# A change to a kernel

A Trainium2 kernel in Tile for eight cores. Each change is traced through the code before it is run; then its result is given, and at the end why.

## The inputs

From the reference program:

~~~python
D_MODEL = 1024
BATCH = 1
SEQ = 512
DEPTH = 1
D_ATTN = 512
HEAD_DIM = 64
N_ATTN_HEADS = D_ATTN // HEAD_DIM
D_CONV = D_MODEL - D_ATTN
N_CONV_GROUPS = D_CONV // 64
CONV_WIDTH = 3
Q_BLOCK = 128
D_IN_PROJ = 3 * D_ATTN + 3 * D_CONV
N_GROUPS = 4
EXPERTS_PER_GROUP = 8
N_EXPERTS = N_GROUPS * EXPERTS_PER_GROUP
TOP_K_IN_GROUP = 2
D_EXPERT = 256
DEEPNORM_ALPHA = (2.0 * DEPTH) ** 0.25
DEEPNORM_BETA = (8.0 * DEPTH) ** -0.25
N_ADA = 6
LN_EPS = 1e-5
kernel_name = "hybrid_stickbreak_shortconv_hmoe_deepnorm_adaln"
_drawn_inputs = setup_float32
def setup_float32(seed: int = 0) -> dict:
    key = jax.random.key(0)
    ks = jax.random.split(key, 20)
    f32 = jnp.float32
    d = D_MODEL
    x = jax.random.normal(ks[0], (BATCH, SEQ, d), f32)
    c = jax.random.normal(ks[1], (BATCH, d), f32)
    w_ada = jax.random.normal(ks[2], (DEPTH, d, N_ADA * d), f32) * (0.1 * d ** -0.5)
    ada_noise = 0.01 * jax.random.normal(ks[3], (DEPTH, N_ADA, d), f32)
    gate_bias = jnp.array([0.0, 0.0, 1.0, 0.0, 0.0, 1.0], f32)[None, :, None]
    b_ada = (ada_noise + gate_bias).reshape(DEPTH, N_ADA * d)
    w_in = jax.random.normal(ks[4], (DEPTH, d, D_IN_PROJ), f32) * d ** -0.5
    conv_w = jax.random.normal(ks[5], (DEPTH, CONV_WIDTH, D_CONV), f32) * CONV_WIDTH ** -0.5
    w_out = jax.random.normal(ks[6], (DEPTH, d, d), f32) * (d ** -0.5 * DEEPNORM_BETA)
    ln1_g = 1.0 + 0.01 * jax.random.normal(ks[7], (DEPTH, d), f32)
    ln1_b = 0.01 * jax.random.normal(ks[8], (DEPTH, d), f32)
    w_router_group = jax.random.normal(ks[9], (DEPTH, d, N_GROUPS), f32) * d ** -0.5
    b_router_group = 0.01 * jax.random.normal(ks[10], (DEPTH, N_GROUPS), f32)
    w_router_expert = jax.random.normal(ks[11], (DEPTH, d, N_EXPERTS), f32) * d ** -0.5
    b_router_expert = 0.01 * jax.random.normal(ks[12], (DEPTH, N_EXPERTS), f32)
    w_gate = jax.random.normal(ks[13], (DEPTH, N_EXPERTS, d, D_EXPERT), f32) * d ** -0.5
    w_up = jax.random.normal(ks[14], (DEPTH, N_EXPERTS, d, D_EXPERT), f32) * d ** -0.5
    w_down = jax.random.normal(ks[15], (DEPTH, N_EXPERTS, D_EXPERT, d), f32) \
        * (D_EXPERT ** -0.5 * DEEPNORM_BETA)
    ln2_g = 1.0 + 0.01 * jax.random.normal(ks[16], (DEPTH, d), f32)
    ln2_b = 0.01 * jax.random.normal(ks[17], (DEPTH, d), f32)
    return {"x": x, "c": c, "w_ada": w_ada, "b_ada": b_ada, "w_in": w_in,
            "conv_w": conv_w, "w_out": w_out, "ln1_g": ln1_g, "ln1_b": ln1_b,
            "w_router_group": w_router_group, "b_router_group": b_router_group,
            "w_router_expert": w_router_expert, "b_router_expert": b_router_expert,
            "w_gate": w_gate, "w_up": w_up, "w_down": w_down,
            "ln2_g": ln2_g, "ln2_b": ln2_b}
def setup_float32(seed=0):
    import zlib
    import numpy as np
    out = dict(_drawn_inputs(seed))
    spreads = {}
    factors = {'ln1_g': 4.21,
     'ln1_b': 4.394,
     'b_router_group': 8.0,
     'b_router_expert': 7.73,
     'ln2_g': 5.714,
     'ln2_b': 5.744}
    for name, (base, spread) in spreads.items():
        noise = np.random.default_rng([zlib.crc32(name.encode()), seed]).standard_normal(out[name].shape)
        drawn = base * np.exp(spread * noise) if base else spread * noise
        out[name] = __import__('jax').numpy.asarray(drawn.astype(out[name].dtype))
    for name, factor in factors.items():
        out[name] = (out[name] * factor).astype(out[name].dtype)
    return out
def setup_inputs():
    return {k: jnp.asarray(v).astype(jnp.bfloat16) for k, v in setup_float32(0).items()}
~~~

## The kernel

This version passes the check below.

~~~python
import concourse.bass as bass
from concourse import mybir
ACT = mybir.ActivationFunctionType
ALU = mybir.AluOpType
AX = mybir.AxisListType
ENG = mybir.EngineType
BF = mybir.dt.bfloat16
F32 = mybir.dt.float32
I32 = mybir.dt.int32
U32 = mybir.dt.uint32
GROUPS = [list(range(8))]
ALPHA = 2.0 ** 0.25
EPS = 1e-5
SCALE = 64 ** -0.5
NEG = -1e30
def input_shard_spec():
    e8 = ("core_a", "core_b", "hbm")
    return {
        "w_ada": (None, e8, None),
        "c": (None, e8),
        "conv_w": (None, None, e8),
        "w_router_group": (None, e8, None),
        "w_router_expert": (None, e8, None),
        "w_gate": (None, e8, None, None),
        "w_up": (None, e8, None, None),
        "w_down": (None, e8, None, None),
    }
def kernel(tc, ins, outs):
    nc = tc.nc
    out = outs[0][0]
    with tc.sbuf_pool(name="sb", bufs=1) as sb, tc.psum_pool(name="ps", bufs=1) as pp:
        with tc.manual_schedule(engines={ENG.PE, ENG.DVE, ENG.Activation, ENG.SP}):
            _body(tc, nc, ins, out, sb, pp)
def _body(tc, nc, ins, out, sb, pp):
    def T(name, shape, dt=F32, tag=None):
        return sb.tile(shape, dt, name=name, tag=tag or name)
    def P(bank, name, shape, dt=F32):
        return pp.tile(shape, dt, name=name, tag="b%d" % bank)
    def coll(dst, sems=1):
        return tc.collective(replica_groups=GROUPS, shared_outs=[dst], sems=sems)
    def send(cc, dst, src, k=0, **kw):
        inc = cc.remote_dma_broadcast_einops(dst, src, remote_sem=cc.sems[k], **kw)
        cc.wait_inc(cc.sems[k], inc, acquire=[dst])
    mm = nc.tensor.matmul
    tr = nc.tensor.transpose
    V, A, G = nc.vector, nc.scalar, nc.gpsimd
    sync_dep = mybir.DependencyInfo(mybir.DependencyClass.Sync, mybir.DependencyReason.DATA)
    chain = []
    def load(dst, src, depth=4):
        d = nc.sync.dma_start(out=dst, in_=src)
        if depth and len(chain) >= depth:
            tc.add_manual_dep(d.ins, chain[-depth].ins.name, sync_dep, reason="load pacing")
        chain.append(d)
        return d
    dum = T("dum", [128, 1])
    G.memset(dum[:], 0.0)
    A.activation(dum[:], dum[:], ACT.Sigmoid)
    ccol = T("ccol", [128, 1], BF)
    nc.sync.dma_start(out=ccol[:], in_=ins["c"].rearrange("o p -> p o"))
    wada1 = T("wada1", [128, 2048], BF)
    nc.sync.dma_start(out=wada1[:], in_=ins["w_ada"][0, :, 0:2048])
    brow = T("brow", [48, 128], BF)
    nc.sync.dma_start(out=brow[:], in_=ins["b_ada"].rearrange("o (n p) -> (o n) p", p=128))
    ap1 = T("ap1", [128, 34])
    ap1b = ap1[:].bitcast(BF)
    nc.sync.dma_start(out=ap1b[:, 32:64], in_=ins["w_router_expert"][0])
    nc.sync.dma_start(out=ap1b[:, 64:68], in_=ins["w_router_group"][0])
    xa = T("xa", [128, 4, 1024], BF)
    xv = ins["x"][0].rearrange("(a p) d -> p a d", p=128)
    for a in range(4):
        nc.scalar.dma_start(out=xa[:, a], in_=xv[:, a])
    pid = nc.sync.partition_id()
    win = T("win", [128, 8, 6, 64], BF)
    winv = ins["w_in"][0].rearrange("(k p) (s c) -> p k s c", p=128, s=6)
    lrow = T("lrow", [32, 128], BF)
    cwt = T("cwt", [128, 3], BF)
    rb = T("rb", [1, 36], BF)
    small = [(lrow[8 * n:8 * n + 8, :], ins[nm].rearrange("o (n p) -> (o n) p", p=128)) for n, nm in enumerate(("ln1_g", "ln1_b", "ln2_g", "ln2_b"))]
    small += [(cwt[64:128, :], ins["conv_w"].rearrange("o k c -> c (o k)")),
              (rb[:, 0:32], ins["b_router_expert"][:, :]), (rb[:, 32:36], ins["b_router_group"][:, :])]
    small = small[4:5] + small[0:4] + small[5:7]
    for s, ws in enumerate((0, 1, 2, 4, 3, 5)):
        nc.sync.dma_start(out=win[:, :, s, :], in_=winv[:, :, ws, bass.ds(pid * 64, 64)])
        if s >= 3:
            nc.sync.dma_start(out=small[s - 3][0], in_=small[s - 3][1])
    wada2 = T("wada2", [128, 4096], BF)
    for n in range(4):
        load(wada2[:, n * 1024:(n + 1) * 1024], ins["w_ada"][0, :, 2048 + n * 1024:2048 + (n + 1) * 1024])
        nc.sync.dma_start(out=small[3 + n][0], in_=small[3 + n][1])
    xo = T("xo", [128, 512], BF)
    for h in range(2):
        load(xo[h * 64:(h + 1) * 64, :], ins["x"][0, bass.ds(pid * 64, 64), h * 512:(h + 1) * 512])
    wout = T("wout", [128, 8, 1024], BF)
    wov = ins["w_out"][0].rearrange("(s k p) n -> s p k n", s=2, p=64)
    for k in range(4):
        for s in range(2):
            load(wout[s * 64:(s + 1) * 64, 2 * k:2 * k + 2], wov[s, :, 2 * k:2 * k + 2])
    wg = T("wg", [128, 4, 8, 256], BF)
    wu = T("wu", [128, 4, 8, 256], BF)
    wd = T("wd", [128, 4, 2, 1024], BF)
    for e in range(4):
        for t, nm in ((wg, "w_gate"), (wu, "w_up")):
            for hh in range(2):
                load(t[:, e, 4 * hh:4 * hh + 4], ins[nm][0, e].rearrange("(k p) f -> p k f", p=128)[:, 4 * hh:4 * hh + 4])
    for hf in range(2):
        for e in range(4):
            load(wd[:, e, :, hf * 512:(hf + 1) * 512], ins["w_down"][0, e].rearrange("(f p) n -> p f n", p=128)[:, :, hf * 512:(hf + 1) * 512])
    idb = T("idb", [128, 128], BF)
    G.memset(idb[:], 1.0)
    G.affine_select(out=idb[:], in_=idb[:], pattern=[[-1, 128]], compare_op=ALU.is_equal, fill=0.0, base=0, channel_multiplier=1)
    negm = T("negm", [128, 128], BF)
    G.memset(negm[:], 0.0)
    G.affine_select(out=negm[:], in_=negm[:], pattern=[[-1, 128]], compare_op=ALU.is_gt, fill=-1e9, base=0, channel_multiplier=1)
    tri = T("tri", [128, 128], BF)
    G.memset(tri[:], 1.0)
    G.affine_select(out=tri[:], in_=tri[:], pattern=[[1, 128]], compare_op=ALU.is_gt, fill=0.0, base=0, channel_multiplier=-1)
    ones = T("ones", [128, 128], BF)
    G.memset(ones[:], 1.0)
    onef = T("onef", [128, 64])
    G.memset(onef[:], 1.0)
    mhalf = T("mhalf", [128, 1])
    G.memset(mhalf[:], -0.5)
    iota32 = T("iota32", [64, 32])
    G.iota(iota32[:], pattern=[[1, 32]], base=0, channel_multiplier=0, allow_small_or_imprecise_dtypes=True)
    iota64 = T("iota64", [128, 64])
    G.iota(iota64[:], pattern=[[1, 64]], base=1, channel_multiplier=0, allow_small_or_imprecise_dtypes=True)
    ip = T("ip", [128, 1], I32)
    G.iota(ip[:], pattern=[[0, 1]], base=0, channel_multiplier=1)
    selv = T("selv", [128, 2, 32])
    G.iota(selv[:], pattern=[[-16, 2], [1, 32]], base=0, channel_multiplier=0, allow_small_or_imprecise_dtypes=True)
    lg = T("lg", [64, 40])
    G.memset(lg[:, 36:40], NEG)
    u = T("u", [128, 514], BF)
    G.memset(u[64:128, 0:2], 0.0)
    pr = []
    for i in range(4):
        L = (i + 1) * 128
        t = T("pr%d" % i, [128, L + 1])
        G.memset(t[:, L:L + 1], 1.0)
        pr.append(t)
    idf2 = T("idf2", [128, 256])
    idf = idf2[:, 0:128]
    V.tensor_copy(idf2[:, 0:128], idb[:])
    V.tensor_copy(idf2[:, 128:256], idb[:])
    ipm = T("ipm", [128, 1], I32)
    V.tensor_scalar(ipm[:], ip[:], 15, None, ALU.bitwise_and)
    sel = T("sel", [128, 2, 32], BF)
    V.tensor_scalar(sel[:], selv[:], ipm[:], None, ALU.is_equal)
    csg = T("csg", [128, 1])
    A.activation(csg[:], ccol[:], ACT.Sigmoid)
    cs = T("cs", [128, 1], BF)
    V.tensor_tensor(out=cs[:], in0=ccol[:], in1=csg[:], op=ALU.mult)
    ag1 = T("ag1", [128, 8, 34])
    with coll(ag1[:]) as cc:
        pa1 = P(7, "pa1", [128, 16])
        for n in range(16):
            mm(pa1[:, n:n + 1], lhsT=wada1[:, n * 128:(n + 1) * 128], rhs=cs[:], start=True, stop=True)
        V.tensor_copy(ap1[:, 0:16], pa1[:])
        pbc = P(6, "pbc", [128, 48], BF)
        tr(pbc[:], brow[:], idb[0:48, 0:48])
        bcol = T("bcol", [128, 48])
        V.tensor_copy(bcol[:], pbc[:])
        send(cc, ag1[:], ap1[:], repeat="R p f -> S p R f")
    xT = [P(q, "xT%d" % q, [128, 2, 512], BF) for q in range(4)]
    for a in range(4):
        for k in range(8):
            tr(xT[k // 2][:, k % 2, a * 128:(a + 1) * 128], xa[:, a, k * 128:(k + 1) * 128], idb[:])
    ad1 = T("ad1", [128, 16])
    V.tensor_reduce(out=ad1[:], in_=ag1[:, :, 0:16].rearrange("p r n -> p n r"), axis=AX.X, op=ALU.add)
    V.tensor_tensor(out=ad1[:], in0=ad1[:], in1=bcol[:, 0:16], op=ALU.add)
    sc1 = T("sc1", [128, 8])
    V.tensor_scalar(sc1[:], ad1[:, 8:16], 1.0, None, ALU.add)
    hT = T("hT", [128, 8, 512], BF)
    for k in range(8):
        src = xT[k // 2][:, k % 2, :]
        if k in (0, 2, 4, 5, 7):
            V.tensor_scalar(hT[:, k], src, sc1[:, k:k + 1], ad1[:, k:k + 1], ALU.mult, ALU.add)
        else:
            A.activation(hT[:, k], src, ACT.Identity, bias=ad1[:, k:k + 1], scale=sc1[:, k:k + 1])
    cat = T("cat", [128, 512], BF)
    catG = T("catG", [128, 8, 64], BF)
    ag2 = T("ag2", [128, 8, 32])
    ap2 = T("ap2", [128, 32])
    pm = [P(4 + m, "pm%d" % m, [128, 512]) for m in range(3)]
    def proj(m, ks):
        for k in ks:
            mm(pm[m][:], lhsT=win[:, k, 2 * m:2 * m + 2, :].rearrange("p s c -> p (s c)"), rhs=hT[:, k], start=(k == 0), stop=(k == 7))
    proj(0, range(8))
    qT = T("qT", [64, 512], BF)
    kT = T("kT", [64, 512], BF)
    A.copy(qT[:], pm[0][0:64, :])
    V.tensor_copy(kT[:], pm[0][64:128, :])
    proj(1, range(4))
    z = {}
    for i in (3, 2, 1, 0):
        L = (i + 1) * 128
        t = P(i, "z%d" % i, [128, L])
        mm(t[:], lhsT=qT[:, i * 128:(i + 1) * 128], rhs=kT[:, 0:L], start=True, stop=False, skip_group_check=True)
        mm(t[:, i * 128:L], lhsT=idb[:], rhs=negm[:], start=False, stop=True, skip_group_check=True)
        z[i] = t
    proj(1, range(4, 8))
    proj(2, range(8))
    st, sg, at = {}, {}, {}
    for i in (3, 2, 1, 0):
        L = (i + 1) * 128
        st[i] = T("st%d" % i, [128, L])
        sg[i] = T("sg%d" % i, [128, L])
        at[i] = T("at%d" % i, [128, L], BF)
        A.activation(st[i][:], z[i][:], ACT.Sigmoid, scale=-SCALE)
    for i in (3, 2, 1, 0):
        A.activation(sg[i][:], z[i][:], ACT.Sigmoid, scale=SCALE)
    vc = T("vc", [128, 512], BF)
    A.copy(vc[:], pm[1][:])
    cb = T("cb", [128, 512])
    A.copy(cb[64:128], pm[2][0:64, :])
    def scan(i):
        L = (i + 1) * 128
        V.tensor_tensor_scan(pr[i][:, 0:L][:, ::-1], st[i][:, ::-1], onef[:, 0:1].to_broadcast([128, L]), 1.0, ALU.mult, ALU.mult)
    def amul(i, e):
        e.tensor_tensor(out=at[i][:], in0=sg[i][:], in1=pr[i][:, 1:(i + 1) * 128 + 1], op=ALU.mult)
    scan(3)
    amul(3, G)
    scan(2)
    amul(2, G)
    scan(1)
    scan(0)
    amul(1, V)
    pv = P(7, "pv", [128, 4, 64], BF)
    for j in range(4):
        tr(pv[:, j], vc[0:64, j * 128:(j + 1) * 128], idb[0:64, 0:64])
    v = T("v", [128, 4, 64], BF)
    amul(0, V)
    V.tensor_copy(v[:], pv[:])
    V.tensor_tensor(out=u[64:128, 2:514], in0=pm[2][64:128, :], in1=vc[64:128, :], op=ALU.mult)
    cwf = T("cwf", [128, 3])
    G.tensor_copy(cwf[64:128], cwt[64:128])
    dg = T("dg", [128, 3, 64], BF)
    for k in range(3):
        G.tensor_scalar(dg[64:128, k], idb[64:128, 64:128], cwf[64:128, k:k + 1], None, ALU.mult)
    po = P(5, "po", [64, 512])
    def attn(i):
        pt = P(i, "pt%d" % i, [128, i + 1, 128], BF)
        for j in range(i + 1):
            tr(pt[:, j], at[i][:, j * 128:(j + 1) * 128], idb[:])
        aT = T("aT%d" % i, [128, i + 1, 128], BF)
        A.copy(aT[:], pt[:])
        return aT
    def av(i, aT):
        for j in range(i + 1):
            mm(po[:, i * 128:(i + 1) * 128], lhsT=v[:, j], rhs=aT[:, j], start=(j == 0), stop=(j == i))
    with coll(ag2[:]) as cc:
        pa2 = P(6, "pa2", [128, 32])
        a3 = attn(3)
        a2 = attn(2)
        a1 = attn(1)
        a0 = attn(0)
        for n in range(32):
            mm(pa2[:, n:n + 1], lhsT=wada2[:, n * 128:(n + 1) * 128], rhs=cs[:], start=True, stop=True)
        V.tensor_copy(ap2[:], pa2[:])
        send(cc, ag2[:], ap2[:], repeat="R p f -> S p R f")
    with coll(catG[:]) as cc:
        av(3, a3)
        av(2, a2)
        pcv = P(4, "pcv", [128, 512])
        for k in range(3):
            mm(pcv[64:128], lhsT=dg[64:128, k], rhs=u[64:128, k:k + 512], start=(k == 0), stop=(k == 2))
        V.tensor_tensor(out=cat[64:128], in0=pcv[64:128], in1=cb[64:128], op=ALU.mult)
        av(1, a1)
        av(0, a0)
        A.copy(cat[0:64], po[:])
        send(cc, catG[:], cat[:], rearrange="R p (S t) -> S p R t")
    plc = P(7, "plc", [128, 32], BF)
    tr(plc[:], lrow[:], idb[0:32, 0:32])
    lcol = T("lcol", [128, 32])
    V.tensor_copy(lcol[:], plc[:])
    ad2 = T("ad2", [128, 32])
    V.tensor_reduce(out=ad2[:], in_=ag2[:].rearrange("p r n -> p n r"), axis=AX.X, op=ALU.add)
    V.tensor_tensor(out=ad2[:], in0=ad2[:], in1=bcol[:, 16:48], op=ALU.add)
    cols = T("cols", [128, 4, 8])
    V.tensor_copy(cols[:, 0], ad2[:, 0:8])
    V.tensor_copy(cols[:, 1], ad2[:, 24:32])
    V.tensor_scalar(cols[:, 2:4].rearrange("p a b -> p (a b)"), lcol[:, 0:16], ALPHA, None, ALU.mult)
    chi = T("chi", [128, 6, 8], BF)
    V.tensor_copy(chi[:, 0:4], cols[:])
    V.tensor_copy(chi[:, 4:6].rearrange("p a b -> p (a b)"), lcol[:, 16:32])
    clo = T("clo", [128, 4, 8], BF)
    V.tensor_tensor(out=clo[:], in0=cols[:], in1=chi[:, 0:4], op=ALU.subtract)
    def row(w, bank, eng, np_=2):
        m, nb_ = 128 // np_, 8 // np_
        r = P(bank, "prow%d" % w, [128, nb_ * 128])
        for j in range(nb_):
            for h in range(np_):
                o = r[h * m:(h + 1) * m, j * 128:(j + 1) * 128]
                n = h * nb_ + j
                tp = (0, h * m)
                mm(o, lhsT=chi[:, w, n:n + 1].to_broadcast([128, m]), rhs=idb[:], start=True, stop=(w >= 4), tile_position=tp)
                if w < 4:
                    mm(o, lhsT=clo[:, w, n:n + 1].to_broadcast([128, m]), rhs=idb[:], start=False, stop=True, tile_position=tp)
        t = T("row%d" % w, [128, nb_ * 128])
        (A.copy if eng is A else V.tensor_copy)(t[:], r[:])
        return t
    gate1r = row(0, 0, A)
    gb = T("gb", [128, 2, 8])
    V.scalar_tensor_tensor(gb[:, 0], ad2[:, 16:24], 1.0, lcol[:, 0:8], ALU.add, ALU.mult)
    V.scalar_tensor_tensor(gb[:, 1], ad2[:, 16:24], 1.0, lcol[:, 8:16], ALU.add, ALU.mult)
    V.tensor_tensor(out=gb[:, 1], in0=gb[:, 1], in1=ad2[:, 8:16], op=ALU.add)
    ng2 = T("ng2", [128, 8])
    V.tensor_scalar(ng2[:], gb[:, 0], -1.0, None, ALU.mult)
    wrf = T("wrf", [128, 8, 36])
    V.tensor_copy(wrf[:], ag1[:].bitcast(BF)[:, :, 32:68])
    wrg = T("wrg", [128, 8, 36])
    V.tensor_tensor(out=wrg[:], in0=wrf[:], in1=ng2[:].unsqueeze(2).to_broadcast([128, 8, 36]), op=ALU.mult)
    rbf = T("rbf", [1, 36])
    V.tensor_copy(rbf[:], rb[:])
    def rstd(mv, nm):
        rs = T("rs" + nm, [128, 1])
        ve = T("ve" + nm, [128, 1])
        V.tensor_scalar(ve[:], mv[:, 1:2], EPS, None, ALU.add)
        G.tensor_tensor(out=rs[:], in0=ve[:], in1=mhalf[:], op=ALU.pow)
        return rs
    H = T("H", [128, 8, 512], BF)
    nb = T("nb", [128, 512], BF)
    with coll(H[:]) as cc:
        pmx = [P(4 + c, "pmx%d" % c, [128, 256]) for c in range(2)]
        for k in range(8):
            for c in range(2):
                for h in range(2):
                    mm(pmx[c][h * 64:(h + 1) * 64], lhsT=catG[:, k], rhs=wout[:, k, h * 512 + c * 256:h * 512 + (c + 1) * 256], start=(k == 0), stop=(k == 7))
        pbi = P(1, "pbi", [64, 36])
        mm(pbi[:], lhsT=onef[0:1, 0:64], rhs=rbf[:], start=True, stop=False)
        for n in range(8):
            mm(pbi[:], lhsT=gb[:, 1, n:n + 1].to_broadcast([128, 64]), rhs=wrf[:, n], start=False, stop=(n == 7))
        pcw = P(2, "pcw", [64, 36])
        for n in range(8):
            mm(pcw[:], lhsT=onef[:], rhs=wrg[:, n], start=(n == 0), stop=(n == 7))
        bib = T("bib", [64, 36])
        A.copy(bib[:], pbi[:])
        cwb = T("cwb", [64, 36])
        A.copy(cwb[:], pcw[:])
        y1 = T("y1", [128, 512])
        st61 = T("st61", [128, 2, 6])
        pnT = P(6, "pnT", [128, 4, 128])
        for c in range(2):
            cs_ = slice(c * 256, (c + 1) * 256)
            V.tensor_tensor(out=y1[:, cs_], in0=pmx[c][:], in1=gate1r[:, cs_], op=ALU.mult)
            V.scalar_tensor_tensor(y1[:, cs_], xo[:, cs_], ALPHA, y1[:, cs_], ALU.mult, ALU.add)
            V.bn_stats(st61[:, c], y1[:, cs_])
        for j in range(2):
            tr(pnT[:, j], y1[:, j * 128:(j + 1) * 128], idf)
        pst = P(3, "pst1", [128, 24])
        sf = st61[:].rearrange("p c s -> p (c s)")
        mm(pst[:, 0:12], lhsT=idf, rhs=sf, start=True, stop=True)
        mm(pst[:, 12:24], lhsT=idf2[:, 64:192], rhs=sf, start=True, stop=True)
        for j in range(2, 4):
            tr(pnT[:, j], y1[:, j * 128:(j + 1) * 128], idf)
        nT = T("nT", [128, 4, 128])
        A.copy(nT[:], pnT[:])
        mv1 = T("mv1", [128, 2])
        V.bn_aggr(mv1[:], pst[:])
        rs1 = rstd(mv1, "1")
        V.tensor_scalar(nb[:], y1[:], mv1[:, 0:1], rs1[:], ALU.subtract, ALU.mult)
        send(cc, H[:], nb[:], repeat="R (q p) f -> S (R p) q f", sizes={"p": 16})
    cw = T("cw", [128, 4, 4])
    comb = T("comb", [64, 32])
    with coll(cw[:]) as cc:
        plg = P(7, "plg", [64, 36])
        for h in range(2):
            for j in range(4):
                mm(plg[:], lhsT=nT[:, j, h * 64:(h + 1) * 64], rhs=wrg[:, h * 4 + j], start=(h == 0 and j == 0), stop=(h == 1 and j == 3))
        t1 = T("t1", [64, 36])
        V.scalar_tensor_tensor(t1[:], cwb[:], mv1[0:64, 0:1], plg[:], ALU.mult, ALU.subtract)
        V.scalar_tensor_tensor(lg[:, 0:36], t1[:], rs1[0:64], bib[:], ALU.mult, ALU.add)
        gm = T("gm", [64, 8])
        V.max(gm[:], lg[:, 32:40])
        gi = T("gi", [64, 8], U32)
        V.max_index(gi[:], gm[:], lg[:, 32:40])
        sn = T("sn", [64, 4])
        A.activation(sn[:], lg[:, 32:36], ACT.Sigmoid, bias=gm[:, 0:1], scale=-1.0)
        pen = T("pen", [64, 4])
        V.tensor_scalar(pen[:], iota32[:, 0:4], gi[:, 0:1], NEG, ALU.not_equal, ALU.mult)
        elm = T("elm", [64, 4, 8])
        V.tensor_tensor(out=elm[:], in0=lg[:, 0:32].rearrange("p (g e) -> p g e", g=4), in1=pen[:].unsqueeze(2).to_broadcast([64, 4, 8]), op=ALU.add)
        elf = elm[:].rearrange("p g e -> p (g e)")
        tm = T("tm", [64, 8])
        V.max(tm[:], elf)
        dd = T("dd", [64, 2])
        V.tensor_tensor(out=dd[:], in0=tm[:, 0:2], in1=tm[:, 0:2][:, ::-1], op=ALU.subtract)
        sp = T("sp", [64, 2])
        A.activation(sp[:], dd[:], ACT.Sigmoid)
        V.reciprocal(sn[:], sn[:])
        ti = T("ti", [64, 8], U32)
        V.max_index(ti[:], tm[:], elf)
        gs = T("gs", [64, 1])
        V.tensor_reduce(out=gs[:], in_=sn[:], axis=AX.X, op=ALU.add)
        V.tensor_scalar(gs[:], gs[:], -4.0, None, ALU.add)
        V.reciprocal(gs[:], gs[:])
        w2 = T("w2", [64, 2])
        V.tensor_scalar(w2[:], sp[:], gs[:], None, ALU.mult)
        c0 = T("c0", [64, 32])
        V.scalar_tensor_tensor(c0[:], iota32[:], ti[:, 0:1], w2[:, 0:1].to_broadcast([64, 32]), ALU.is_equal, ALU.mult)
        c1 = T("c1", [64, 32])
        V.scalar_tensor_tensor(c1[:], iota32[:], ti[:, 1:2], w2[:, 1:2].to_broadcast([64, 32]), ALU.is_equal, ALU.mult)
        V.tensor_tensor(out=comb[:], in0=c0[:], in1=c1[:], op=ALU.add)
        send(cc, cw[:], comb[:], rearrange="R (a p) (S e) -> S (R p) a e", sizes={"p": 16, "e": 4})
    g1r = row(2, 3, A)
    b1r = row(3, 5, A)
    g2r = row(4, 0, A, np_=4)
    b2r = row(5, 3, A, np_=4)
    gate2r = T("gate2r", [128, 2, 512])
    for h in range(2):
        r = P(1 + h, "prg%d" % h, [128, 512])
        for j in range(4):
            o = r[:, j * 128:(j + 1) * 128]
            n = h * 4 + j
            mm(o, lhsT=chi[:, 1, n:n + 1].to_broadcast([128, 128]), rhs=idb[:], start=True, stop=False)
            mm(o, lhsT=clo[:, 1, n:n + 1].to_broadcast([128, 128]), rhs=idb[:], start=False, stop=True)
        A.copy(gate2r[:, h], r[:])
    nbias = T("nbias", [128, 1])
    V.scalar_tensor_tensor(nbias[:], mv1[:, 0:1], -1.0, rs1[:], ALU.mult, ALU.mult)
    n1 = T("n1", [128, 512])
    A.activation(n1[:], y1[:], ACT.Identity, bias=nbias[:], scale=rs1[:])
    yr = T("yr", [128, 2, 4, 512], BF)
    yp = T("yp", [128, 2, 4, 512], BF, tag="hT")
    with tc.collective(replica_groups=GROUPS, shared_outs=[yr[:]], sems=3) as cc:
        mk = T("mk", [128, 4, 4], BF)
        V.tensor_scalar(mk[:].rearrange("p a e -> p (a e)"), cw[:].rearrange("p a e -> p (a e)"), 0.0, None, ALU.not_equal)
        ppos = P(7, "ppos", [128, 4, 4])
        mm(ppos[:], lhsT=tri[:], rhs=mk[:], start=True, stop=False, skip_group_check=True)
        for a in range(3):
            for b in range(a + 1, 4):
                mm(ppos[:, b], lhsT=ones[:], rhs=mk[:, a], start=False, stop=(a == 2), skip_group_check=True)
        posm = T("posm", [128, 4, 4])
        V.scalar_tensor_tensor(posm[:], ppos[:], 1.0, mk[:], ALU.add, ALU.mult)
        oh = T("oh", [128, 4, 4, 64], BF)
        ow = T("ow", [128, 4, 4, 64], BF)
        for a in range(4):
            V.tensor_tensor(out=oh[:, a], in0=iota64[:].unsqueeze(1).to_broadcast([128, 4, 64]), in1=posm[:, a].unsqueeze(2).to_broadcast([128, 4, 64]), op=ALU.is_equal)
        hg = T("hg", [128, 8, 256], BF, tag="wada1")
        pow_ = None
        for q in range(4):
            pg = P(q, "pg%d" % q, [128, 2, 256])
            for kk in range(2):
                d = q * 2 + kk
                h, j = d // 4, d % 4
                for a in range(4):
                    mm(pg[:, kk], lhsT=H[:, h * 4 + a, j * 128:(j + 1) * 128], rhs=oh[:, a].rearrange("p e s -> p (e s)"), start=(a == 0), stop=(a == 3))
            d = q * 2
            A.activation(hg[:, d], pg[:, 0], ACT.Identity, bias=gb[:, 1, d:d + 1], scale=gb[:, 0, d:d + 1])
            d += 1
            V.tensor_scalar(hg[:, d], pg[:, 1], gb[:, 0, d:d + 1], gb[:, 1, d:d + 1], ALU.mult, ALU.add)
        for a in range(4):
            V.tensor_tensor(out=ow[:, a], in0=oh[:, a], in1=cw[:, a].unsqueeze(2).to_broadcast([128, 4, 64]), op=ALU.mult)
        ys = T("ys", [128, 2, 1024], BF)
        hid = []
        for pr_ in range(2):
            pgu = P(5 + pr_, "pgu%d" % pr_, [128, 2, 2, 2, 64])
            for ee in range(2):
                e = pr_ * 2 + ee
                for gu, w in ((0, wg), (1, wu)):
                    for f in range(2):
                        for k in range(8):
                            mm(pgu[:, gu, ee, f], lhsT=w[:, e, k, f * 128:(f + 1) * 128], rhs=hg[:, k, e * 64:(e + 1) * 64], start=(k == 0), stop=(k == 7))
            sgt = T("sgt%d" % pr_, [128, 256])
            gv = pgu[:, 0].rearrange("p e f s -> p (e f s)")
            uv = pgu[:, 1].rearrange("p e f s -> p (e f s)")
            A.activation(sgt[:], gv, ACT.Sigmoid)
            V.tensor_tensor(out=sgt[:], in0=gv, in1=sgt[:], op=ALU.mult)
            hd = T("hid%d" % pr_, [128, 2, 2, 64], BF)
            V.tensor_tensor(out=hd[:].rearrange("p e f s -> p (e f s)"), in0=uv, in1=sgt[:], op=ALU.mult)
            hid.append(hd)
            if pr_ == 0:
                pow_ = P(4, "pow", [128, 4, 2, 128], BF)
                for a in range(4):
                    for q in range(2):
                        tr(pow_[:, a, q], ow[:, a, 2 * q:2 * q + 2].rearrange("p e s -> p (e s)"), idb[:])
                owT = T("owT", [128, 4, 2, 128], BF)
                A.copy(owT[:], pow_[:])
                x1 = T("x1", [128, 512])
                V.tensor_tensor(out=x1[:], in0=n1[:], in1=g1r[:], op=ALU.mult)
                V.tensor_tensor(out=x1[:], in0=x1[:], in1=b1r[:], op=ALU.add)
        pz = [P(6 + t, "pz%d" % t, [128, 256]) for t in range(2)]
        for t in range(2):
            for q in range(4):
                h = q // 2
                mm(pz[t][q * 32:(q + 1) * 32], lhsT=idf2[h * 64:(h + 1) * 64, h * 64 + t * 32:h * 64 + t * 32 + 32],
                   rhs=x1[h * 64:(h + 1) * 64, (q % 2) * 256:(q % 2 + 1) * 256], start=True, stop=False, tile_position=(h * 64, q * 32), skip_group_check=True)
        def add(t, hf):
            for a in range(2):
                for q in (2 * hf, 2 * hf + 1):
                    mm(pz[t][q * 32:(q + 1) * 32], lhsT=sel[:, a], rhs=yr[:, hf, 2 * t + a, (q % 2) * 256:(q % 2 + 1) * 256],
                       start=False, stop=(a == 1), tile_position=(0, q * 32), skip_group_check=True)
        for hf in range(2):
            for pr_ in range(2):
                pd = P(4 + pr_, "pd%d%d" % (pr_, hf), [128, 512])
                for f in range(2):
                    for ee in range(2):
                        mm(pd[ee * 64:(ee + 1) * 64], lhsT=hid[pr_][:, ee, f], rhs=wd[:, pr_ * 2 + ee, f, hf * 512:(hf + 1) * 512], start=(f == 0), stop=(f == 1))
                V.tensor_tensor(out=ys[:, pr_, hf * 512:(hf + 1) * 512], in0=pd[:], in1=gate2r[:, hf], op=ALU.mult)
            for a in range(4):
                py = P(a, "py%d%d" % (hf, a), [128, 512])
                for pr_ in range(2):
                    mm(py[:], lhsT=owT[:, a, pr_], rhs=ys[:, pr_, hf * 512:(hf + 1) * 512], start=(pr_ == 0), stop=(pr_ == 1))
                (V.tensor_copy if a % 2 else A.copy)(yp[:, hf, a], py[:])
                if hf == 1 and a % 2:
                    send(cc, yr[:, 1, a - 1:a + 1], yp[:, 1, a - 1:a + 1], k=1 + a // 2, rearrange="R (S p) a f -> S (R p) a f", sizes={"p": 16})
            if hf == 0:
                send(cc, yr[:, 0], yp[:, 0], k=0, rearrange="R (S p) a f -> S (R p) a f", sizes={"p": 16})
        add(0, 0)
        add(1, 0)
        add(0, 1)
        add(1, 1)
    def ln2(t):
        st6 = T("st62%d" % t, [128, 6])
        V.bn_stats(st6[:], pz[t][:])
        pst = P(2 + t, "pst2%d" % t, [128, 24])
        for k in range(4):
            mm(pst[:, 6 * k:6 * k + 6], lhsT=idf2[:, 32 * k:32 * k + 128], rhs=st6[:], start=True, stop=True)
        mv = T("mv2%d" % t, [128, 2])
        V.bn_aggr(mv[:], pst[:])
        rs = rstd(mv, "2%d" % t)
        y2 = T("y2%d" % t, [128, 256])
        V.scalar_tensor_tensor(y2[:], pz[t][:], mv[:, 0:1], g2r[:], ALU.subtract, ALU.mult)
        o2 = T("o2%d" % t, [128, 256], BF)
        V.scalar_tensor_tensor(o2[:], y2[:], rs[:], b2r[:], ALU.mult, ALU.add)
        return o2
    O = T("O", [128, 2, 8, 256], BF, tag="xa")
    with tc.collective(replica_groups=GROUPS, shared_outs=[O[:]], sems=2) as cc:
        for t in range(2):
            o2 = ln2(t)
            send(cc, O[:, t], o2[:], k=t, repeat="R p f -> S p R f")
    ov = out.rearrange("(r t i) (q f) -> t q i r f", r=8, t=2, q=4)
    for t in range(2):
        for q in range(4):
            (nc.scalar if q % 2 else nc.sync).dma_start(out=ov[t, q], in_=O[q * 32:(q + 1) * 32, t])
~~~

## The check

Each version is built for the chip and then run in the instruction-level simulator with its race detector on. The run must end, and the outputs must be finite and agree with the reference within bounds. A version can fail by a data race, a semaphore race, a deadlock, NaN or inf, wrong values, a read of memory that it has not written, or a refusal by the build. The simulator fills memory that was never written with NaN and refuses most reads of bytes that still belong to an earlier tile. Tile gives a tile its slot at its first write; tiles of one tag take their slots in the order in which the code first writes them, while other ready work may be reordered; a deadlock over slots is found when the kernel is built.

## Change 1, to the kernel above

~~~diff
--- before.py
+++ after.py
@@ -57,14 +57,14 @@
     A.activation(dum[:], dum[:], ACT.Sigmoid)
     ccol = T("ccol", [128, 1], BF)
     nc.sync.dma_start(out=ccol[:], in_=ins["c"].rearrange("o p -> p o"))
+    ap1 = T("ap1", [128, 34])
+    ap1b = ap1[:].bitcast(BF)
+    nc.sync.dma_start(out=ap1b[:, 32:64], in_=ins["w_router_expert"][0])
+    nc.sync.dma_start(out=ap1b[:, 64:68], in_=ins["w_router_group"][0])
     wada1 = T("wada1", [128, 2048], BF)
     nc.sync.dma_start(out=wada1[:], in_=ins["w_ada"][0, :, 0:2048])
     brow = T("brow", [48, 128], BF)
     nc.sync.dma_start(out=brow[:], in_=ins["b_ada"].rearrange("o (n p) -> (o n) p", p=128))
-    ap1 = T("ap1", [128, 34])
-    ap1b = ap1[:].bitcast(BF)
-    nc.sync.dma_start(out=ap1b[:, 32:64], in_=ins["w_router_expert"][0])
-    nc.sync.dma_start(out=ap1b[:, 64:68], in_=ins["w_router_group"][0])
     xa = T("xa", [128, 4, 1024], BF)
     xv = ins["x"][0].rearrange("(a p) d -> p a d", p=128)
     for a in range(4):
@@ -90,21 +90,34 @@
     xo = T("xo", [128, 512], BF)
     for h in range(2):
         load(xo[h * 64:(h + 1) * 64, :], ins["x"][0, bass.ds(pid * 64, 64), h * 512:(h + 1) * 512])
-    wout = T("wout", [128, 8, 1024], BF)
-    wov = ins["w_out"][0].rearrange("(s k p) n -> s p k n", s=2, p=64)
-    for k in range(4):
-        for s in range(2):
-            load(wout[s * 64:(s + 1) * 64, 2 * k:2 * k + 2], wov[s, :, 2 * k:2 * k + 2])
+    wo = T("wo", [128, 1024], BF)
+    for s in range(2):
+        load(wo[s * 64:(s + 1) * 64, :], ins["w_out"][0, bass.ds(pid * 64 + s * 512, 64), :])
     wg = T("wg", [128, 4, 8, 256], BF)
     wu = T("wu", [128, 4, 8, 256], BF)
     wd = T("wd", [128, 4, 2, 1024], BF)
+    rest = []
     for e in range(4):
         for t, nm in ((wg, "w_gate"), (wu, "w_up")):
             for hh in range(2):
-                load(t[:, e, 4 * hh:4 * hh + 4], ins[nm][0, e].rearrange("(k p) f -> p k f", p=128)[:, 4 * hh:4 * hh + 4])
-    for hf in range(2):
-        for e in range(4):
-            load(wd[:, e, :, hf * 512:(hf + 1) * 512], ins["w_down"][0, e].rearrange("(f p) n -> p f n", p=128)[:, :, hf * 512:(hf + 1) * 512])
+                rest.append((t[:, e, 4 * hh:4 * hh + 4], ins[nm][0, e].rearrange("(k p) f -> p k f", p=128)[:, 4 * hh:4 * hh + 4]))
+    for e in range(4):
+        for f in range(2):
+            rest.append((wd[:, e, f], ins["w_down"][0, e, f * 128:(f + 1) * 128, :]))
+    def ld(n, gate=None):
+        for _ in range(n):
+            d = load(*rest.pop(0))
+            if gate is not None:
+                tc.add_manual_dep(d.ins, gate.ins.name, sync_dep, reason="load pacing")
+    ld(6)
+    zz = T("zz", [128, 512], BF)
+    V.memset(zz[:], 0.0)
+    nw = [0]
+    def warm(n, bank):
+        nw[0] += 1
+        pw = P(bank, "pw%d" % nw[0], [128, 512])
+        for _ in range(n):
+            mm(pw[:], lhsT=zz[:, 0:128], rhs=zz[:], start=True, stop=True)
     idb = T("idb", [128, 128], BF)
     G.memset(idb[:], 1.0)
     G.affine_select(out=idb[:], in_=idb[:], pattern=[[-1, 128]], compare_op=ALU.is_equal, fill=0.0, base=0, channel_multiplier=1)
@@ -126,8 +139,8 @@
     G.iota(iota64[:], pattern=[[1, 64]], base=1, channel_multiplier=0, allow_small_or_imprecise_dtypes=True)
     ip = T("ip", [128, 1], I32)
     G.iota(ip[:], pattern=[[0, 1]], base=0, channel_multiplier=1)
-    selv = T("selv", [128, 2, 32])
-    G.iota(selv[:], pattern=[[-16, 2], [1, 32]], base=0, channel_multiplier=0, allow_small_or_imprecise_dtypes=True)
+    selv = T("selv", [128, 4, 64])
+    G.iota(selv[:], pattern=[[-16, 4], [1, 64]], base=0, channel_multiplier=0, allow_small_or_imprecise_dtypes=True)
     lg = T("lg", [64, 40])
     G.memset(lg[:, 36:40], NEG)
     u = T("u", [128, 514], BF)
@@ -144,7 +157,7 @@
     V.tensor_copy(idf2[:, 128:256], idb[:])
     ipm = T("ipm", [128, 1], I32)
     V.tensor_scalar(ipm[:], ip[:], 15, None, ALU.bitwise_and)
-    sel = T("sel", [128, 2, 32], BF)
+    sel = T("sel", [128, 4, 64], BF)
     V.tensor_scalar(sel[:], selv[:], ipm[:], None, ALU.is_equal)
     csg = T("csg", [128, 1])
     A.activation(csg[:], ccol[:], ACT.Sigmoid)
@@ -152,6 +165,7 @@
     V.tensor_tensor(out=cs[:], in0=ccol[:], in1=csg[:], op=ALU.mult)
     ag1 = T("ag1", [128, 8, 34])
     with coll(ag1[:]) as cc:
+        warm(8, 5)
         pa1 = P(7, "pa1", [128, 16])
         for n in range(16):
             mm(pa1[:, n:n + 1], lhsT=wada1[:, n * 128:(n + 1) * 128], rhs=cs[:], start=True, stop=True)
@@ -163,6 +177,7 @@
         send(cc, ag1[:], ap1[:], repeat="R p f -> S p R f")
     xT = [P(q, "xT%d" % q, [128, 2, 512], BF) for q in range(4)]
     for a in range(4):
+        warm(1, 5)
         for k in range(8):
             tr(xT[k // 2][:, k % 2, a * 128:(a + 1) * 128], xa[:, a, k * 128:(k + 1) * 128], idb[:])
     ad1 = T("ad1", [128, 16])
@@ -177,15 +192,16 @@
             V.tensor_scalar(hT[:, k], src, sc1[:, k:k + 1], ad1[:, k:k + 1], ALU.mult, ALU.add)
         else:
             A.activation(hT[:, k], src, ACT.Identity, bias=ad1[:, k:k + 1], scale=sc1[:, k:k + 1])
-    cat = T("cat", [128, 512], BF)
-    catG = T("catG", [128, 8, 64], BF)
+    catp = T("catp", [128, 4, 8, 16], BF)
     ag2 = T("ag2", [128, 8, 32])
     ap2 = T("ap2", [128, 32])
     pm = [P(4 + m, "pm%d" % m, [128, 512]) for m in range(3)]
     def proj(m, ks):
         for k in ks:
             mm(pm[m][:], lhsT=win[:, k, 2 * m:2 * m + 2, :].rearrange("p s c -> p (s c)"), rhs=hT[:, k], start=(k == 0), stop=(k == 7))
-    proj(0, range(8))
+    warm(4, 5)
+    for k in range(8):
+        proj(0, [k])
     qT = T("qT", [64, 512], BF)
     kT = T("kT", [64, 512], BF)
     A.copy(qT[:], pm[0][0:64, :])
@@ -225,13 +241,6 @@
     scan(1)
     scan(0)
     amul(1, V)
-    pv = P(7, "pv", [128, 4, 64], BF)
-    for j in range(4):
-        tr(pv[:, j], vc[0:64, j * 128:(j + 1) * 128], idb[0:64, 0:64])
-    v = T("v", [128, 4, 64], BF)
-    amul(0, V)
-    V.tensor_copy(v[:], pv[:])
-    V.tensor_tensor(out=u[64:128, 2:514], in0=pm[2][64:128, :], in1=vc[64:128, :], op=ALU.mult)
     cwf = T("cwf", [128, 3])
     G.tensor_copy(cwf[64:128], cwt[64:128])
     dg = T("dg", [128, 3, 64], BF)
@@ -249,42 +258,61 @@
         for j in range(i + 1):
             mm(po[:, i * 128:(i + 1) * 128], lhsT=v[:, j], rhs=aT[:, j], start=(j == 0), stop=(j == i))
     with coll(ag2[:]) as cc:
-        pa2 = P(6, "pa2", [128, 32])
-        a3 = attn(3)
-        a2 = attn(2)
-        a1 = attn(1)
-        a0 = attn(0)
+        pa2 = P(4, "pa2", [128, 32])
         for n in range(32):
             mm(pa2[:, n:n + 1], lhsT=wada2[:, n * 128:(n + 1) * 128], rhs=cs[:], start=True, stop=True)
-        V.tensor_copy(ap2[:], pa2[:])
+        A.copy(ap2[:], pa2[:])
         send(cc, ag2[:], ap2[:], repeat="R p f -> S p R f")
-    with coll(catG[:]) as cc:
-        av(3, a3)
-        av(2, a2)
-        pcv = P(4, "pcv", [128, 512])
-        for k in range(3):
-            mm(pcv[64:128], lhsT=dg[64:128, k], rhs=u[64:128, k:k + 512], start=(k == 0), stop=(k == 2))
-        V.tensor_tensor(out=cat[64:128], in0=pcv[64:128], in1=cb[64:128], op=ALU.mult)
-        av(1, a1)
-        av(0, a0)
-        A.copy(cat[0:64], po[:])
-        send(cc, catG[:], cat[:], rearrange="R p (S t) -> S p R t")
-    plc = P(7, "plc", [128, 32], BF)
+    pv = P(7, "pv", [128, 4, 64], BF)
+    for j in range(4):
+        tr(pv[:, j], vc[0:64, j * 128:(j + 1) * 128], idb[0:64, 0:64])
+    v = T("v", [128, 4, 64], BF)
+    amul(0, V)
+    V.tensor_copy(v[:], pv[:])
+    V.tensor_tensor(out=u[64:128, 2:514], in0=pm[2][64:128, :], in1=vc[64:128, :], op=ALU.mult)
+    a3 = attn(3)
+    a2 = attn(2)
+    av(3, a3)
+    pcv = P(4, "pcv", [128, 512])
+    for k in range(3):
+        mm(pcv[64:128], lhsT=dg[64:128, k], rhs=u[64:128, k:k + 512], start=(k == 0), stop=(k == 2))
+    a1 = attn(1)
+    a0 = attn(0)
+    av(2, a2)
+    av(1, a1)
+    av(0, a0)
+    nat = "c (S a p) -> c S a p"
+    V.tensor_tensor(out=catp[64:128].rearrange("c a S p -> c S a p"), in0=pcv[64:128].rearrange(nat, S=8, a=4),
+                    in1=cb[64:128].rearrange(nat, S=8, a=4), op=ALU.mult)
+    cat_done = A.copy(catp[0:64].rearrange("c a S p -> c S a p"), po[:].rearrange(nat, S=8, a=4))
+    ld(2, cat_done)
+    ymp = T("ymp", [128, 4, 1024], BF)
+    ymr = T("ymr", [128, 4, 1024], BF)
+    pmx = [P(6 + c, "pmx%d" % c, [128, 256]) for c in range(2)]
+    with tc.collective(replica_groups=GROUPS, shared_outs=[ymr[:]], sems=4) as cc:
+        for a in range(4):
+            for h in range(2):
+                py = P(2 * (a % 2) + h, "pmp%d%d" % (a, h), [128, 512])
+                mm(py[:], lhsT=catp[:, a].rearrange("c S p -> c (S p)"), rhs=wo[:, h * 512:(h + 1) * 512], start=True, stop=True)
+                (V.tensor_copy if h else A.copy)(ymp[:, a, h * 512:(h + 1) * 512], py[:])
+            send(cc, ymr[:, a], ymp[:, a], k=a, rearrange="R (S p) f -> S (R p) f", sizes={"p": 16})
+    ad2 = T("ad2", [128, 32])
+    V.tensor_reduce(out=ad2[:], in_=ag2[:].rearrange("p r n -> p n r"), axis=AX.X, op=ALU.add)
+    V.tensor_tensor(out=ad2[:], in0=ad2[:], in1=bcol[:, 16:48], op=ALU.add)
+    chi = T("chi", [128, 6, 8], BF)
+    clo = T("clo", [128, 4, 8], BF)
+    V.tensor_copy(chi[:, 0], ad2[:, 0:8])
+    V.tensor_tensor(out=clo[:, 0], in0=ad2[:, 0:8], in1=chi[:, 0], op=ALU.subtract)
+    plc = P(4, "plc", [128, 32], BF)
     tr(plc[:], lrow[:], idb[0:32, 0:32])
     lcol = T("lcol", [128, 32])
     V.tensor_copy(lcol[:], plc[:])
-    ad2 = T("ad2", [128, 32])
-    V.tensor_reduce(out=ad2[:], in_=ag2[:].rearrange("p r n -> p n r"), axis=AX.X, op=ALU.add)
-    V.tensor_tensor(out=ad2[:], in0=ad2[:], in1=bcol[:, 16:48], op=ALU.add)
     cols = T("cols", [128, 4, 8])
-    V.tensor_copy(cols[:, 0], ad2[:, 0:8])
     V.tensor_copy(cols[:, 1], ad2[:, 24:32])
     V.tensor_scalar(cols[:, 2:4].rearrange("p a b -> p (a b)"), lcol[:, 0:16], ALPHA, None, ALU.mult)
-    chi = T("chi", [128, 6, 8], BF)
-    V.tensor_copy(chi[:, 0:4], cols[:])
+    V.tensor_copy(chi[:, 1:4], cols[:, 1:4])
     V.tensor_copy(chi[:, 4:6].rearrange("p a b -> p (a b)"), lcol[:, 16:32])
-    clo = T("clo", [128, 4, 8], BF)
-    V.tensor_tensor(out=clo[:], in0=cols[:], in1=chi[:, 0:4], op=ALU.subtract)
+    V.tensor_tensor(out=clo[:, 1:4], in0=cols[:, 1:4], in1=chi[:, 1:4], op=ALU.subtract)
     def row(w, bank, eng, np_=2):
         m, nb_ = 128 // np_, 8 // np_
         r = P(bank, "prow%d" % w, [128, nb_ * 128])
@@ -299,7 +327,7 @@
         t = T("row%d" % w, [128, nb_ * 128])
         (A.copy if eng is A else V.tensor_copy)(t[:], r[:])
         return t
-    gate1r = row(0, 0, A)
+    gate1r = row(0, 5, A)
     gb = T("gb", [128, 2, 8])
     V.scalar_tensor_tensor(gb[:, 0], ad2[:, 16:24], 1.0, lcol[:, 0:8], ALU.add, ALU.mult)
     V.scalar_tensor_tensor(gb[:, 1], ad2[:, 16:24], 1.0, lcol[:, 8:16], ALU.add, ALU.mult)
@@ -321,11 +349,10 @@
     H = T("H", [128, 8, 512], BF)
     nb = T("nb", [128, 512], BF)
     with coll(H[:]) as cc:
-        pmx = [P(4 + c, "pmx%d" % c, [128, 256]) for c in range(2)]
-        for k in range(8):
+        for a in range(4):
             for c in range(2):
                 for h in range(2):
-                    mm(pmx[c][h * 64:(h + 1) * 64], lhsT=catG[:, k], rhs=wout[:, k, h * 512 + c * 256:h * 512 + (c + 1) * 256], start=(k == 0), stop=(k == 7))
+                    mm(pmx[c][h * 64:(h + 1) * 64], lhsT=sel[:, a], rhs=ymr[:, a, h * 512 + c * 256:h * 512 + (c + 1) * 256], start=(a == 0), stop=(a == 3))
         pbi = P(1, "pbi", [64, 36])
         mm(pbi[:], lhsT=onef[0:1, 0:64], rhs=rbf[:], start=True, stop=False)
         for n in range(8):
@@ -339,12 +366,13 @@
         A.copy(cwb[:], pcw[:])
         y1 = T("y1", [128, 512])
         st61 = T("st61", [128, 2, 6])
-        pnT = P(6, "pnT", [128, 4, 128])
+        pnT = P(0, "pnT", [128, 4, 128])
         for c in range(2):
             cs_ = slice(c * 256, (c + 1) * 256)
-            V.tensor_tensor(out=y1[:, cs_], in0=pmx[c][:], in1=gate1r[:, cs_], op=ALU.mult)
+            y1_ = V.tensor_tensor(out=y1[:, cs_], in0=pmx[c][:], in1=gate1r[:, cs_], op=ALU.mult)
             V.scalar_tensor_tensor(y1[:, cs_], xo[:, cs_], ALPHA, y1[:, cs_], ALU.mult, ALU.add)
             V.bn_stats(st61[:, c], y1[:, cs_])
+        ld(5, y1_)
         for j in range(2):
             tr(pnT[:, j], y1[:, j * 128:(j + 1) * 128], idf)
         pst = P(3, "pst1", [128, 24])
@@ -369,7 +397,8 @@
                 mm(plg[:], lhsT=nT[:, j, h * 64:(h + 1) * 64], rhs=wrg[:, h * 4 + j], start=(h == 0 and j == 0), stop=(h == 1 and j == 3))
         t1 = T("t1", [64, 36])
         V.scalar_tensor_tensor(t1[:], cwb[:], mv1[0:64, 0:1], plg[:], ALU.mult, ALU.subtract)
-        V.scalar_tensor_tensor(lg[:, 0:36], t1[:], rs1[0:64], bib[:], ALU.mult, ALU.add)
+        lg_ = V.scalar_tensor_tensor(lg[:, 0:36], t1[:], rs1[0:64], bib[:], ALU.mult, ALU.add)
+        ld(2, lg_)
         gm = T("gm", [64, 8])
         V.max(gm[:], lg[:, 32:40])
         gi = T("gi", [64, 8], U32)
@@ -419,11 +448,16 @@
     V.scalar_tensor_tensor(nbias[:], mv1[:, 0:1], -1.0, rs1[:], ALU.mult, ALU.mult)
     n1 = T("n1", [128, 512])
     A.activation(n1[:], y1[:], ACT.Identity, bias=nbias[:], scale=rs1[:])
-    yr = T("yr", [128, 2, 4, 512], BF)
-    yp = T("yp", [128, 2, 4, 512], BF, tag="hT")
-    with tc.collective(replica_groups=GROUPS, shared_outs=[yr[:]], sems=3) as cc:
+    x1 = T("x1", [128, 512])
+    V.tensor_tensor(out=x1[:], in0=n1[:], in1=g1r[:], op=ALU.mult)
+    V.tensor_tensor(out=x1[:], in0=x1[:], in1=b1r[:], op=ALU.add)
+    warm(8, 6)
+    yr = T("yr", [128, 4, 2, 512], BF)
+    yp = T("yp", [128, 4, 2, 512], BF, tag="hT")
+    with tc.collective(replica_groups=GROUPS, shared_outs=[yr[:]], sems=4) as cc:
         mk = T("mk", [128, 4, 4], BF)
-        V.tensor_scalar(mk[:].rearrange("p a e -> p (a e)"), cw[:].rearrange("p a e -> p (a e)"), 0.0, None, ALU.not_equal)
+        mk_ = V.tensor_scalar(mk[:].rearrange("p a e -> p (a e)"), cw[:].rearrange("p a e -> p (a e)"), 0.0, None, ALU.not_equal)
+        ld(len(rest), mk_)
         ppos = P(7, "ppos", [128, 4, 4])
         mm(ppos[:], lhsT=tri[:], rhs=mk[:], start=True, stop=False, skip_group_check=True)
         for a in range(3):
@@ -451,10 +485,19 @@
         for a in range(4):
             V.tensor_tensor(out=ow[:, a], in0=oh[:, a], in1=cw[:, a].unsqueeze(2).to_broadcast([128, 4, 64]), op=ALU.mult)
         ys = T("ys", [128, 2, 1024], BF)
+        def down(pr_, hf):
+            pd = P(2 * pr_ + hf, "pd%d%d" % (pr_, hf), [128, 512])
+            for f in range(2):
+                for ee in range(2):
+                    mm(pd[ee * 64:(ee + 1) * 64], lhsT=hid[pr_][:, ee, f], rhs=wd[:, pr_ * 2 + ee, f, hf * 512:(hf + 1) * 512], start=(f == 0), stop=(f == 1))
+            V.tensor_tensor(out=ys[:, pr_, hf * 512:(hf + 1) * 512], in0=pd[:], in1=gate2r[:, hf], op=ALU.mult)
         hid = []
         for pr_ in range(2):
             pgu = P(5 + pr_, "pgu%d" % pr_, [128, 2, 2, 2, 64])
             for ee in range(2):
+                if pr_ and ee:
+                    for hf in range(2):
+                        down(0, hf)
                 e = pr_ * 2 + ee
                 for gu, w in ((0, wg), (1, wu)):
                     for f in range(2):
@@ -475,10 +518,7 @@
                         tr(pow_[:, a, q], ow[:, a, 2 * q:2 * q + 2].rearrange("p e s -> p (e s)"), idb[:])
                 owT = T("owT", [128, 4, 2, 128], BF)
                 A.copy(owT[:], pow_[:])
-                x1 = T("x1", [128, 512])
-                V.tensor_tensor(out=x1[:], in0=n1[:], in1=g1r[:], op=ALU.mult)
-                V.tensor_tensor(out=x1[:], in0=x1[:], in1=b1r[:], op=ALU.add)
-        pz = [P(6 + t, "pz%d" % t, [128, 256]) for t in range(2)]
+        pz = [P((7, 5)[t], "pz%d" % t, [128, 256]) for t in range(2)]
         for t in range(2):
             for q in range(4):
                 h = q // 2
@@ -487,28 +527,23 @@
         def add(t, hf):
             for a in range(2):
                 for q in (2 * hf, 2 * hf + 1):
-                    mm(pz[t][q * 32:(q + 1) * 32], lhsT=sel[:, a], rhs=yr[:, hf, 2 * t + a, (q % 2) * 256:(q % 2 + 1) * 256],
+                    mm(pz[t][q * 32:(q + 1) * 32], lhsT=sel[:, a, 0:32], rhs=yr[:, 2 * t + a, hf, (q % 2) * 256:(q % 2 + 1) * 256],
                        start=False, stop=(a == 1), tile_position=(0, q * 32), skip_group_check=True)
-        for hf in range(2):
-            for pr_ in range(2):
-                pd = P(4 + pr_, "pd%d%d" % (pr_, hf), [128, 512])
-                for f in range(2):
-                    for ee in range(2):
-                        mm(pd[ee * 64:(ee + 1) * 64], lhsT=hid[pr_][:, ee, f], rhs=wd[:, pr_ * 2 + ee, f, hf * 512:(hf + 1) * 512], start=(f == 0), stop=(f == 1))
-                V.tensor_tensor(out=ys[:, pr_, hf * 512:(hf + 1) * 512], in0=pd[:], in1=gate2r[:, hf], op=ALU.mult)
-            for a in range(4):
-                py = P(a, "py%d%d" % (hf, a), [128, 512])
-                for pr_ in range(2):
-                    mm(py[:], lhsT=owT[:, a, pr_], rhs=ys[:, pr_, hf * 512:(hf + 1) * 512], start=(pr_ == 0), stop=(pr_ == 1))
-                (V.tensor_copy if a % 2 else A.copy)(yp[:, hf, a], py[:])
-                if hf == 1 and a % 2:
-                    send(cc, yr[:, 1, a - 1:a + 1], yp[:, 1, a - 1:a + 1], k=1 + a // 2, rearrange="R (S p) a f -> S (R p) a f", sizes={"p": 16})
-            if hf == 0:
-                send(cc, yr[:, 0], yp[:, 0], k=0, rearrange="R (S p) a f -> S (R p) a f", sizes={"p": 16})
-        add(0, 0)
-        add(1, 0)
-        add(0, 1)
-        add(1, 1)
+        down(1, 0)
+        down(1, 1)
+        n = 0
+        for t in range(2):
+            for hf in range(2):
+                for a in (2 * t, 2 * t + 1):
+                    py = P((4, 6, 0, 1, 2, 3)[n % 6], "py%d" % n, [128, 512])
+                    for pr_ in range(2):
+                        mm(py[:], lhsT=owT[:, a, pr_], rhs=ys[:, pr_, hf * 512:(hf + 1) * 512], start=(pr_ == 0), stop=(pr_ == 1))
+                    (V.tensor_copy if n in (2, 5, 7) else A.copy)(yp[:, a, hf], py[:])
+                    n += 1
+                send(cc, yr[:, 2 * t:2 * t + 2, hf], yp[:, 2 * t:2 * t + 2, hf], k=2 * t + hf, rearrange="R (S p) a f -> S (R p) a f", sizes={"p": 16})
+        for t in range(2):
+            for hf in range(2):
+                add(t, hf)
     def ln2(t):
         st6 = T("st62%d" % t, [128, 6])
         V.bn_stats(st6[:], pz[t][:])
~~~

### Trace

1. Hunks in order.
 - `ap1` loads move ahead of `wada1` on SP.
 - `wout` (16 KiB) becomes `wo` [128,1024]. Expert loads go into list `rest`, drained by `ld(n, gate)`. `zz` and `warm` appear.
 - `selv`/`sel` grow to [128,4,64].
 - `warm` runs on banks 5, 5, 5 and later 6.
 - `cat`/`catG` are replaced by `catp` [128,4,8,16].
 - `pv`, `amul(0)`, `v`, `u` move after the `ag2` send, and `pa2` goes to bank 4.
 - New `ymp`/`ymr` exchange with `sems=4`; `pmx` moves to banks 6/7, with the reduction through `sel`.
 - `chi`/`clo` are built in two parts, `plc` goes to bank 4, `gate1r` to 5, `pnT` to 0.
 - `x1` moves earlier; `yr`/`yp` become [128,4,2,512] with `sems=4`.
 - `down` uses banks 0-3, `pz` 7/5, `py` rotates over six banks.

2. Load list. `rest` gets 4 x 2 x 2 = 16 gate/up pieces and 4 x 2 = 8 down pieces, 24 in all. Drains are 6, 2, 5, 2, which is 15, then `ld(len(rest), mk_)` with 9. The argument is evaluated before popping, so all 24 are issued. The last drain holds piece 15 (`wu` e=3, second half) and the eight `wd` pieces, all before the first `w[:, e, k, ...]` read in the code. `wd[:, e, f]` is [128,1024], matching `w_down[0, e, f*128:(f+1)*128, :]`.

3. Can a gated load block SP in a cycle? `cat_done` needs PE and ACT work whose SP loads (`win`, `wada2`) come earlier. `y1_` needs `ymr`, whose sends are above it. `lg_` needs `nT`, `wrg`, `rs1`, no later load. `mk_` needs `cw`, whose send is above it. The pacing edge to `chain[-4]` points backwards. Even if sends were triggered from SP, each send a gate depends on precedes it, on every core alike. No cycle.

4. `wo` rows. `pid * 64 + s * 512`, at pid=7, s=1: 960..1023, in range. Partitions 0-63 hold attention channels pid*64.., 64-127 conv channels 512+pid*64... `catp[0:64]` comes from `po`, `catp[64:128]` from `pcv`. These agree. `w_out` is not in the shard spec, so it is whole.

5. `catp` layout. `nat` splits token = S*64 + a*16 + p; the output view permutes to c S a p. Both views are [64,8,4,16]: partition plus three free dims. The multiply takes one PSUM input, `pcv`, and SBUF `cb`, both at partition 64. Legal. `catp[:, a]` gives contiguous (S p) = 128 weight columns.

6. Exchange. a=0: `py` rows are (S p) for tokens S*64+p; banks 0,1. a=1: banks 2,3. a=2: banks 0,1 again, after the copies of a=0. a=3: banks 2,3. `"R (S p) f -> S (R p) f"` puts core R's partial at partitions R*16+p. `sel[:, a]` is 1 where j - 16a == partition & 15; for a=3, j=50, partitions with low bits 2 are taken, token 50 = 3*16+2. Summed over R and four a, rows 0..63 each get their eight partials once. `ipm` is still computed before `sel`. Columns `h*512 + c*256` match the old ones. `start` at a=0 for h=0 and h=1 falls in different quadrants, since output rows are 0-63 and 64-127; the Trainium skill's PSUM page limits the clearing to the quadrants written, so interleaved groups do not disturb each other.

7. Does rounding partials to bf16 spoil routing? Eight partials of about 0.2 times the activation size each give an error near 3.5e-4 of that size, about the error from rounding `cat` itself. A close routing tie could flip, but this is comparable to existing noise. Small risk, unproved.

8. Bank 5. Writes run `pw1`..`pw5`, `pw6`, then `pm1`, `po`, `gate1r`, `row3`, `pgu0`, `pz1`. `pm1` is created before `warm(4, 5)` writes `pw6`. Does that deadlock? The slot is given at first write, and `pm1` is first written in `proj(1, ...)`, after `pw6` is finished. `pm1` is read by `A.copy(vc...)` before `av(3, a3)`; `po` by `cat_done` before `row(0, 5, A)`. Closed.

9. `warm` data. `V.memset(zz[:], 0.0)` precedes every use; the `pw` tiles are never read. Each matmul has `start=True`, and no other group is open in that bank. Finite and harmless.

10. Bank 4: `pm0` (read for `qT`, `kT`), `pa2` (read by `A.copy`), `pcv` (read by the product), `plc`, `pow_`, `py0`, `py6`. Bank 6: `pbc`, `pm2`, `pmx0`, `pw7`, `pgu1`, `py1`, `py7`. `pm2` is last read by the `u` product, above `pmx`. Bank 7: `pa1`, `pv`, `pmx1`, `plg`, `ppos`, `pz0`. Every last read stands before the next first write.

11. Banks 0-3: `xT`, `z`, `pt`, `pmp`, then `pnT` (0), `pbi` (1), `pcw` (2), `pst1` (3), row copies, `prg`, `pg`, `pd`, `py`. `pd00`,`pd01` go to 0,1 after `hg` evacuation; `pd10`,`pd11` to 2,3. `py` n=2..5 goes to 0,1,2,3 after the four `ys` products; `pst2` uses 2,3 after `py4`,`py5` are copied. Closed.

12. Moved code. DVE runs `amul(1)`, `amul(0)`, `v`, `u`, the product for `catp`. PE transposes `vc` after ACT wrote it; `attn(0)` follows `amul(0, V)`. `av` follows the `v` copy. `dg` is written on GpSimd from `cwf` before `pcv`. Nothing waits forward.

13. `cols[:, 0]` is no longer written. Reads are now `cols[:, 1:4]` only; `chi[:, 0]` and `clo[:, 0]` come from `ad2`. `ad2` reads `ag2` after its acquire. No unwritten read.

14. `down(0, hf)` runs at pr_=1, ee=1. `hid[0]` is appended, `gate2r` copied, the first `pgu1` groups are complete. `hid[1]` precedes `down(1, 0)`. Each `ys` slice is written before `py`.

15. Second exchange. n=0,1 are t=0 hf=0; last n=6,7 are a=2,3, hf=1. Sends use k = 0,1,2,3 with `sems=4`. Both slices are [128,2,512]. `add` reads `yr[:, 2t+a, hf, (q%2)*256...]` with q in (2hf, 2hf+1), and `sel[:, a, 0:32]` equals the old table. The identity seed `start=True` precedes each accumulation in its quadrant. All eight (a, hf) slices are copied before their send.

16. `x1` earlier: `n1`, `g1r`, `b1r` are all issued above. DVE waits for ACT there, and that ACT work needs nothing later from DVE.

17. Space. Removed 16384+1024+1024; added 2048+8192+8192+1024+1024, plus 1152 for `sel` and `selv`: +3200 bytes. A rough sum of tiles is near 201,000 bytes per partition against about 212,800. Over 5 KiB remains.

18. Semaphores. Collective sems go from 10 to 14. How the builder assigns them is not printed. Each `cc.sems[k]` takes one send and one wait, so no wait can be met by another increment in the printed lines.

19. Weighing. No certain fault was found. The riskiest new access is the read of `ymr[:, a, ...]` by the `pmx` matmuls; `cc.wait_inc(cc.sems[k], inc, acquire=[dst])` with k=a closes it. What remains is bf16 partial rounding near routing ties. The forecast is a pass.

Verdict before the run: it passes the check (chance of passing: 83 in 100).

### Result

The version passed the check.

## Why change 1 passed

A near version deadlocked:

~~~text
concourse.bass_interp.DeadlockException: Deadlock detected!
Tile pa2_394 (needed by I-395, InstMatmult from kernel.py::263) is waiting for a slot of tag 'b6' of pool 'ps' (bufs=1); all of that tag's slots are held by pm2_308.
If the tiles on a line above must be live at the same time, raise bufs= for their tag or give some of them another tag.
Core 0, ins I-396, InstMatmult from kernel.py::263 deadlocked waiting for instruction I-395, InstMatmult from kernel.py::263 to start in instruction I-396
Core 0, ins I-397, InstMatmult from kernel.py::263 deadlocked waiting for instruction I-396, InstMatmult from kernel.py::263 to start in instruction I-397
[cut]
~~~

From that version to this one:

~~~diff
--- before.py
+++ after.py
@@ -259,5 +259,5 @@
             mm(po[:, i * 128:(i + 1) * 128], lhsT=v[:, j], rhs=aT[:, j], start=(j == 0), stop=(j == i))
     with coll(ag2[:]) as cc:
-        pa2 = P(6, "pa2", [128, 32])
+        pa2 = P(4, "pa2", [128, 32])
         for n in range(32):
             mm(pa2[:, n:n + 1], lhsT=wada2[:, n * 128:(n + 1) * 128], rhs=cs[:], start=True, stop=True)
~~~

The easiest place to break was PSUM bank 6. Change 1 moves the `pa2` matmuls ahead of `V.tensor_tensor(out=u[64:128, 2:514], in0=pm[2][64:128, :], ...)`, the last reader of `pm2`, which holds tag `b6`.

The near version keeps `pa2 = P(6, "pa2", [128, 32])`. Its message says that `pa2_394` waits for a slot of `b6` held by `pm2_308`. By the printed code, the `u` product stands on DVE behind `V.tensor_copy(v[:], pv[:])`. That copy needs the `pv` transposes, which stand on PE behind the `pa2` matmuls, and `manual_schedule` names both PE and DVE. The wait closes on itself; the printed part of the message names only the slot and the queued matmuls, so this second half is read from the code's order, not from the message.

The passing line is `pa2 = P(4, "pa2", [128, 32])`. The earlier holder of `b4` is `pm0`, whose only readers, the copies into `qT` and `kT`, stand well above. `A.copy(ap2[:], pa2[:])` then frees the bank before `pcv`. In the starting kernel bank 6 was safe because the `u` product stood above `pa2`.

The deciding rule, from the message and the slot rule of the check: with one buffer per tag, the holder's last reader must be able to run without anything queued behind the new tile's first write.

The trace in hindsight. The forecast was right. Step 10 decided it: it lists `pm0`, `pa2`, `pcv` in bank 4 and places the last read of `pm2` above `pmx`. Step 12 adds the DVE order. The trace did not say why `pa2` had to leave bank 6, so the sharpest risk was closed without being named.



The recount of 24 loads, +3200 bytes and 14 collective semaphores agrees. Step 7 rested on an estimated partial size, step 17 on a rough total, and step 18 on unseen semaphore assignment; step 3 allowed for sends from SP. The pass settles the rounding, space and semaphore doubts for these inputs in the simulator; a chip was not run.

To carry over. When matmuls are moved ahead of other work in a manually ordered kernel, find the last reader of the tile that holds their PSUM tag. Check that this reader, and all it waits for on its own queue, does not depend on instructions queued behind the moved matmuls.
